# A change to a kernel

A Trainium2 kernel in raw Bass. Each change is traced through the code before it is run; then its result is given, and at the end why.

## The inputs

From the reference program:

~~~python
D_MODEL = 1024
BATCH = 1
SEQ = 2048
DEPTH = 1
DEC_BATCH = 8
DEC_SEQ = 8
PAST_LEN = 16384
PAGE_SIZE = 128
MIX_W = D_MODEL
N_HEADS_ATT = 8
N_KV_HEADS = 2
HEAD_DIM_ATT = 64
GQA_GROUP = N_HEADS_ATT // N_KV_HEADS
ATT_W = N_HEADS_ATT * HEAD_DIM_ATT
WINDOW = 128
ATT_BLOCK = WINDOW
NUM_BUCKETS = 32
MAX_DISTANCE = 128
N_HEADS_MLSTM = 4
DV_MLSTM = (MIX_W - ATT_W) // N_HEADS_MLSTM
DK_MLSTM = DV_MLSTM // 2
MLSTM_W = N_HEADS_MLSTM * DV_MLSTM
MLSTM_CHUNK = 64
D_FF = 4 * D_MODEL
EPS = 1e-6
SPLIT_SIZES = (ATT_W, N_KV_HEADS * HEAD_DIM_ATT, N_KV_HEADS * HEAD_DIM_ATT,
               N_HEADS_MLSTM * DK_MLSTM, N_HEADS_MLSTM * DK_MLSTM, MLSTM_W, MLSTM_W,
               2 * N_HEADS_MLSTM)
IN_COLS = sum(SPLIT_SIZES)
kernel_name = 'hymba_swa_sink_mlstm_decode_step'
_drawn_inputs = setup_inputs
def setup_inputs(seed: int = 0) -> dict:
    key = jax.random.key(seed)
    ks = jax.random.split(key, 24)
    f32 = jnp.float32
    nrm = lambda k, shape, scale: scale * jax.random.normal(k, shape, f32)
    win_cache = min(WINDOW, PAST_LEN)
    return {
        'x_prompt': nrm(ks[0], (BATCH, SEQ, D_MODEL), 1.0),
        'x_sample': nrm(ks[1], (DEC_BATCH, DEC_SEQ, D_MODEL), 1.0),
        'cache_k_win': nrm(ks[2], (DEPTH, DEC_BATCH, win_cache, N_KV_HEADS, HEAD_DIM_ATT), 1.0),
        'cache_v_win': nrm(ks[3], (DEPTH, DEC_BATCH, win_cache, N_KV_HEADS, HEAD_DIM_ATT), 1.0),
        'state_C': nrm(ks[4], (DEPTH, DEC_BATCH, N_HEADS_MLSTM, DK_MLSTM, DV_MLSTM), 0.3),
        'state_n': nrm(ks[5], (DEPTH, DEC_BATCH, N_HEADS_MLSTM, DK_MLSTM), 0.3),
        'state_m': 1.0 + nrm(ks[6], (DEPTH, DEC_BATCH, N_HEADS_MLSTM), 0.5),
        'rel_bias': nrm(ks[7], (NUM_BUCKETS, N_HEADS_ATT), 0.5),
        'norm_mix': 1.0 + nrm(ks[8], (DEPTH, D_MODEL), 0.02),
        'w_in': nrm(ks[9], (DEPTH, D_MODEL, IN_COLS), D_MODEL ** -0.5),
        'b_gates': jnp.concatenate([nrm(ks[10], (DEPTH, N_HEADS_MLSTM), 0.1),
                                    3.0 + nrm(ks[11], (DEPTH, N_HEADS_MLSTM), 0.1)], axis=-1),
        'attn_sinks': nrm(ks[12], (DEPTH, N_HEADS_ATT), 0.5),
        'norm_attn_out': 1.0 + nrm(ks[13], (DEPTH, ATT_W), 0.02),
        'norm_mlstm_out': 1.0 + nrm(ks[14], (DEPTH, MLSTM_W), 0.02),
        'w_out': nrm(ks[15], (DEPTH, MIX_W, D_MODEL), MIX_W ** -0.5),
        'norm_mlp': 1.0 + nrm(ks[16], (DEPTH, D_MODEL), 0.02),
        'w_up': nrm(ks[17], (DEPTH, D_MODEL, D_FF), D_MODEL ** -0.5),
        'w_down': nrm(ks[18], (DEPTH, D_FF, D_MODEL), D_FF ** -0.5),
        'norm_final': 1.0 + nrm(ks[19], (D_MODEL,), 0.02),
    }
def setup_inputs(seed=0):
    import zlib
    import numpy as np
    out = dict(_drawn_inputs(seed))
    spreads = {}
    factors = {'attn_sinks': 8.0,
     'norm_attn_out': 5.334,
     'norm_mlstm_out': 5.588,
     'norm_mlp': 3.784,
     'norm_final': 2.839}
    for name, (base, spread) in spreads.items():
        noise = np.random.default_rng([zlib.crc32(name.encode()), seed]).standard_normal(out[name].shape)
        drawn = base * np.exp(spread * noise) if base else spread * noise
        out[name] = __import__('jax').numpy.asarray(drawn.astype(out[name].dtype))
    for name, factor in factors.items():
        out[name] = (out[name] * factor).astype(out[name].dtype)
    return out
~~~

## The kernel

This version passes the check below. Parts that the changes do not touch are left out, as marked.

~~~python
import math
from contextlib import ExitStack
import concourse.bass as bass
from concourse import mybir
F32 = mybir.dt.float32
F32R = mybir.dt.float32r
ALU = mybir.AluOpType
ACT = mybir.ActivationFunctionType
AX_X = mybir.AxisListType.X
P = 128
D = 1024
KT = D // P
SEQ = 2048
DECB, DECT = 8, 8
NS = DECB * DECT
H, KVH, DH = 8, 2, 64
GQ = H // KVH
WIN = 128
HM, DK, DV = 4, 64, 128
FF = 4 * D
NBUCKET = 32
EPS = 1e-6
LEAST = -3e38
MASKED = -1e30
# ... lines 25 to 28 left out
BLK = TQ // P
# ... lines 30 to 65 left out
    def __init__(self, sem, per, first=0, extra=0):
        self.sem, self.per, self.first, self.extra = sem, per, first, extra
        self.n = 0
    def at(self, q, n):
        v = q * self.per + n + self.first + (self.extra if q > QI else 0)
        assert not isinstance(v, int) or v > 0
        return v
# ... lines 73 to 94 left out
def hymba_layer(nc, x_prompt, x_sample, cache_k_win, cache_v_win, state_C, state_n, state_m, rel_bias,
# ... lines 96 to 100 left out
    with ctx:
        def sb(name, shape, dt=F32, where=ctx):
            return where.enter_context(nc.sbuf_tensor(name, shape, dt))
        raw = [sb(f"w_raw{s}", [P, WMAX // 2]) for s in range(RAW)]
        w_hi = [sb(f"w_hi{b}", [P, WMAX], F32R) for b in range(UNIT_BUFS)]
        w_lo = [sb(f"w_lo{b}", [P, WMAX], F32R) for b in range(UNIT_BUFS)]
        a_hi = sb("a_hi", [P, KT, TMAX], F32R)
        a_lo = sb("a_lo", [P, KT, TMAX], F32R)
        x1 = sb("x1", [P, BLK + 1, D])
        square = sb("square", [P, 5, P])
        ident, triu, ntriu, cmask, ones = (square[:, i, :] for i in range(5))
        bias = sb("bias", [P, H, 2 * P])
        g_mlp = sb("g_mlp", [P, D])
        gains = sb("gains", [P, 2, KT])
        g_final = sb("g_final", [P, D])
        nsink = sb("nsink", [P, H])
        sink = sb("sink", [P, H])
        bgate = sb("bgate", [P, 2 * HM])
        kk = sb("kk", [P, 2, P + TMAX])
        vv = sb("vv", [P, BLK + 2, KVH, DH + 1])
        Cst = sb("Cst", [P, 2, 2, DV + 1])
        mp = sb("mp", [HM, BLK + 1])
        wide = sb("wide", [P, H, 2 * P])
        PT = sb("PT", [P, 4, 4 * P])
# ... lines 125 to 131 stand in the diff
        knew = sb("knew", [NS, KVH * DH])
        ms = sb("ms", [HM, 2, DECB])
        sinkc = sb("sinkc", [P, 4])
        nsinkc = sb("nsinkc", [P, 4])
        phase = ExitStack()
        zT = sb("zT", [P, 8, TMAX], where=phase)
        vm = sb("vm", [P, BLK, HM, DV + 1], where=phase)
        om = sb("om", [P, BLK, HM * DV], where=phase)
        DT = sb("DT", [P, HM, P], where=phase)
        ST = sb("ST", [P, HM, P], where=phase)
        ib = sb("ib", [P, 2, P], where=phase)
        qI = sb("qI", [P, 2, P], where=phase)
        kw = sb("kw", [P, HM, DK], where=phase)
        hm = sb("hm", [P, HM, DV], where=phase)
        og = sb("og", [P, HM, DV], where=phase)
        Mrow, grow, brow, Mrel = (t[0:HM, :, :] for t in (DT, ST, hm, og))
        both = sb("both", [P, 2, 4 * P], where=phase)
        ogain, osq = both[:, 0, :], both[:, 1, :]
        osum = sb("osum", [P, NS], where=phase)
        vms = sb("vms", [NS, HM, DV + 1], where=phase)
        oms = sb("oms", [NS, HM, DV], where=phase)
        phase.close()
        phase = ExitStack()
        u_hi = [sb(f"u_hi{b}", [P, 4, TMAX], F32R, phase) for b in range(2)]
        u_lo = [sb(f"u_lo{b}", [P, 4, TMAX], F32R, phase) for b in range(2)]
        relu = sb("relu", [P, 2, TMAX], where=phase)
        usq = sb("usq", [P, 2, TMAX], where=phase)
        phase.close()
        eps_col = st[:, 146:147]
        srow = Mline[0:HM, 0:5 * NS].rearrange("p (i t) -> p i t", i=5)
        def flat(t):
            return t[(slice(None),) * len(t.shape)].rearrange("p a b c -> p (a b c)" if len(t.shape) == 4 else "p a b -> p (a b)")
        s_p = flat(wide)[:, 0:768].rearrange("p (n k) -> p n k", n=4)
        ones_col = vv[:, :, :, DH]
        s_pt = flat(PT)[:, 0:1024].rearrange("p (n k) -> p n k", n=4)
        kwm = flat(PT)[:, 1024:2048].rearrange("p (b c) -> p b c", b=4)
# ... lines 168 to 182 left out
        zs = slice(TQ, TMAX)
        ps = [ctx.enter_context(nc.psum_tensor(f"ps{b}", [P, 512], F32)) for b in range(8)]
        bias_line = nc.dram_tensor("bias_line", [H, 3 * P], F32, kind="Internal").ap()
        bias_dram = nc.dram_tensor("bias_rows", [H, P, 3 * P], F32, kind="Internal").ap()
        def signal(name, per, first=0, extra=0):
            return Signal(ctx.enter_context(nc.semaphore(name)), per, first, extra)
# ... lines 189 to 231 left out
        m_out, m_add, ib_ok, d_ok = signal("m_out", BLK), signal("m_add", BLK), signal("ib_ok", BLK), signal("d_ok", BLK)
        s_out, s_ok = signal("s_out", BLK), signal("s_ok", BLK)
        k_out, kw_ok = signal("k_out", BLK), signal("kw_ok", BLK)
# ... lines 235 to 241 stand in the diff
         s_p_ok, s_ptout, s_ptv, s_pta, s_o, s_os, s_on, s_osq, s_osum, s_oss, s_kwm, s_c, s_cok, s_new, s_res, s_nst, s_gread,
         s_mix_vec, s_mix_act, s_split, s_nin, s_nout, s_ncopy) = (
            signal("s_" + n, 0) for n in (
                "in bias0 ck msk cs rows rowsok rrows cols ccols kout kok sout nmax sum "
# ... lines 246 to 271 left out
        def _(sp):
            sp.dma_start(square[:, :, :], c_square).then_inc(first_in.sem, 16)
# ... lines 274 to 353 left out
        def ahead(j):
            return P, j % 2, slice(j * P, (j + 1) * P)
        def ahead_stats(b, k):
            return st[:, 224 + 4 * k + 2 * b:226 + 4 * k + 2 * b]
        def sx_stat(k):
            return st[0:NS, 148 + k:149 + k]
        def sink_share(j):
            return st[:, 72 + 8 * (j % 2):80 + 8 * (j % 2)]
        def values_at(g):
            return ps[7 - g][:, 0:GQ * (DH + 1)].rearrange("p (h e) -> p h e", h=GQ)
        def tmp_tile(n):
            return PT[:, n % 2, :]
        @block.gpsimd
        def _(pool):
            pool.wait_ge(bias_vec.sem, bias_vec.at(0, 1))
            pool.dma_start(bias_line, bias_by_distance).then_inc(bias_moved.sem, 16)
            pool.wait_ge(bias_moved.sem, bias_moved.at(0, 16))
            pool.dma_start(bias_dram, bias_line.unsqueeze(1).broadcast_to([H, P, 3 * P])).then_inc(bias_moved.sem, 16)
# ... lines 372 to 381 left out
                        src = bass.AP(attn_sinks.tensor, n // 2 * GQ, [[1, GQ], [0, DECT], [1, 1]])
                        pool.dma_start(sinkc[b4 * 32:(b4 + 1) * 32, n:n + 1], src).then_inc(s_in.sem, 16)
            def lines(q):
# ... lines 385 to 392 stand in the diff
            pool.wait_ge(h_sq.sem, h_sq.at(QI, BLK))
            pool.memset(s_bias, MASKED).then_inc(s_bias0.sem, 1)
            with nc.allow_non_contiguous_dma("n, and short rows of the bias"):
                for h in range(H):
                    g, par = h // GQ, h % 2
                    pool.dma_start(qs[g * DH:(g + 1) * DH, :, h % GQ, :], zT[par * DH:(par + 1) * DH, h // 2, zs].rearrange("p (b t) -> p b t", b=DECB)).then_inc(s_in.sem, 16)
                pool.wait_ge(s_bias0.sem, s_bias0.at(0, 1))
                W3 = 3 * P
                for g in range(KVH):
                    for half in range(2):
                        for b4 in range(4):
                            rs = slice(b4 * 32, (b4 + 1) * 32)
                            at = g * GQ * P * W3 + P - 1
                            src = bass.AP(bias_dram.tensor, at, [[P * W3, GQ], [W3 - 1, DECT], [1, P]])
                            pool.dma_start(s_bias[rs, 2 * g + half, 0:P], src).then_inc(s_in.sem, 16)
                            src = bass.AP(bias_dram.tensor, at + P, [[P * W3, GQ], [W3 - 1, DECT], [1, DECT]])
                            c = P + (half * 4 + b4) * DECT
                            pool.dma_start(s_bias[rs, 2 * g + half, c:c + DECT], src).then_inc(s_in.sem, 16)
# ... lines 411 to 417 left out
                for par in range(2):
                    rs = slice(par * DK, (par + 1) * DK)
                    pool.dma_start(Cs[rs, :, 0:DV], state_C[0].rearrange("b h d e -> (b h) d e").rearrange("(n g) d e -> g d n e", g=2)[par]).then_inc(s_cs.sem, 16)
# ... lines 421 to 424 left out
                pool.dma_start(vwin_sample[0, :, WIN - DECT:WIN], vv[0:NS, BLK + 1, :, 0:DH]).then_inc(fin_out.sem, 16)
                pool.wait_ge(s_os.sem, s_os.at(0, 1))
                for g in range(KVH):
                    pool.dma_start(osn[(1 - g) * DH:(2 - g) * DH, 2 * g:2 * g + 2, :], osg[g * DH:(g + 1) * DH, 1 - g:GQ:2, :]).then_inc(s_on.sem, 16)
# ... lines 429 to 431 left out
                for par in range(2):
                    rs = slice(par * DK, (par + 1) * DK)
                    pool.dma_start(C_sample[0].rearrange("b h d e -> (b h) d e").rearrange("(n g) d e -> g d n e", g=2)[par], Cs[rs, :, 0:DV]).then_inc(s_res.sem, 16)
# ... lines 435 to 445 left out
            pool.dma_start(kwin_prompt[0, 0].rearrange("t g d -> t (g d)"), kwin[:, :]).then_inc(fin_out.sem, 16)
            pool.dma_start(vwin_prompt[0, 0], vv[:, BLK, :, 0:DH]).then_inc(fin_out.sem, 16)
# ... lines 448 to 451 left out
        def _(eng):
# ... lines 453 to 493 left out
            def square_tile(q, last, n):
                NT = BLK + 1 if last else BLK
                R = NS if n == BLK else P
# ... lines 497 to 501 left out
            def high_tile(q, n):
                R = NS if n == BLK else P
# ... lines 504 to 515 left out
            def final_square(q, n):
                NT = BLK + 1
                R = NS if n == BLK else P
# ... lines 519 to 523 left out
            def store_y(q, j, src):
                R = NS if j == BLK else P
# ... lines 526 to 555 left out
            def high_ahead(q, b):
                for j in (2 * b, 2 * b + 1):
                    R, _, cs = ahead(j)
                    for m in range(2):
                        eng.wait_ge(nx_gained.sem, nx_gained.at(q, 2 * j + m + 1))
                        eng.activation(a_hi[:, 4 * m:4 * m + 4, cs], tmp_tile(m)[:, 0:4 * R].rearrange("p (k t) -> p k t", k=4), ACT.Copy).then_inc(nx_high.sem, 1)
# ... lines 562 to 571 left out
            def quarter(q, last):
# ... lines 573 to 584 left out
                for u in range(U_T):
# ... lines 586 to 601 left out
                    if 4 in FM_TILES[u]:
                        for g in range(2):
                            eng.wait_ge(fm_read.sem, fm_read.at(q, 5 * NNI))
                            eng.dma_start(kk[g * DH:(g + 1) * DH, 1, P:P + TQ], kk[(1 - g) * DH:(2 - g) * DH, 0, P:P + TQ]).then_inc(swapped.sem, 16)
# ... lines 606 to 624 left out
                for j in range(BLK):
                    cs = slice(j * P, (j + 1) * P)
                    for h in range(H):
                        if h % GQ == 0:
                            eng.wait_ge(negmax.sem, negmax.at(q, 2 * j + h // GQ + 1))
                        own = wide[:, h, :] if q or j else wide[:, h, P:2 * P]
                        exp(own, own, bias=st[:, 64 + h:65 + h]).then_inc(exp_ok.sem, 1)
# ... lines 632 to 652 left out
                for j in range(BLK):
                    cs = slice(j * P, (j + 1) * P)
                    high_part(q, j + 1, a_hi[:, 0:4, cs], zT[:, 0:4, cs])
                o, plan = 0, o_plan(last)
                for j in range(BLK):
                    eng.wait_ge(m_out.sem, m_out.at(q, j + 1))
                    if j:
                        eng.wait_ge(qi_ok.sem, qi_ok.at(q, j))
                    if j > 1:
                        eng.wait_ge(c_ok.sem, c_ok.at(q, j - 1))
                    for par in range(2):
                        rs = slice(par * DK, (par + 1) * DK)
                        src = ps[4][rs, :].rearrange("p (i g t) -> p g i t", g=2, i=2)[:, par]
                        exp(ib[rs, :, :], src)
                        ins = exp(st[rs, 116 + 2 * (j % 2):118 + 2 * (j % 2)], src[:, :, P - 1])
                    ins.then_inc(ib_ok.sem, 1)
                    if j == 0:
                        guess_rsqrt(q, 1, st[:, 96:96 + BLK], st[:, 104:104 + BLK])
                    eng.wait_ge(m_add.sem, m_add.at(q, j + 1))
                    eng.wait_ge(c_cols.sem, c_cols.at(q, 3))
                    for h in range(HM):
                        ins = exp(DT[:, h, :], DT[:, h, :], bias=cols[:, 1, j, h:h + 1])
# ... lines 675 to 773 left out
            def sample_act(step):
# ... lines 775 to 779 left out
                elif step == "columns":
                    eng.wait_ge(s_cols.sem, s_cols.at(0, 1))
# ... lines 782 to 786 left out
                    for par in range(2):
                        rs = slice(par * DK, (par + 1) * DK)
# ... lines 789 to 841 left out
        def _(eng):
# ... lines 843 to 849 left out
            def tt(out, a, b, op):
                return eng.tensor_tensor(out, a, b, op)
            def refine(q, n, v, y, out, tmp, ready=None):
# ... lines 853 to 862 left out
                eng.tensor_scalar(tmp, tmp, -0.5, 1.5, ALU.mult, ALU.add).then_inc(vec.sem, 1)
# ... lines 864 to 869 left out
            def scale_tile(q, n, sq, root):
                R = NS if n == BLK else P
                v, y, tmp, out = (st[0:R, c + n:c + n + 1] for c in (8, 16, 140, 132))
                eng.wait_ge(ssq.sem, ssq.at(q, sq))
                eng.tensor_scalar(v, st[0:R, n:n + 1], 1.0 / D, EPS, ALU.mult, ALU.add).then_inc(vec.sem, 1)
# ... lines 875 to 882 left out
                eng.scalar_tensor_tensor(out, tmp, 1.5, y, ALU.add, ALU.mult).then_inc(vec.sem, 1)
                eng.wait_ge(vec.sem, vec.next(q))
            def norm_tile(q, last, n):
                R = NS if n == BLK else P
# ... lines 887 to 890 left out
            def low_tile(q, n):
                R = NS if n == BLK else P
# ... lines 893 to 896 left out
            def final_norm(q):
                eng.wait_ge(ssq.sem, ssq.at(q, 2 * BLK))
                eng.tensor_scalar(st[:, 8:8 + BLK], st[:, 0:BLK], 1.0 / D, EPS, ALU.mult, ALU.add).then_inc(var.sem, 1)
# ... lines 900 to 903 left out
            def final_tile(q, n):
                R = NS if n == BLK else P
# ... lines 906 to 916 left out
            def gates(q, R, tiles, absd):
                nt = tiles.stop - tiles.start
                tt(gz[0:R, tiles, :], gz[0:R, tiles, :], bgate[0:R, :].unsqueeze(1).broadcast_to([R, nt, 2 * HM]), ALU.add).then_inc(vec.sem, 1)
# ... lines 920 to 940 left out
            def stabilise(q, n, w, before, buffers, rel, out, ready):
# ... lines 942 to 950 left out
                tt(out(64), grow, Mrow[:, :, w - 1:w].broadcast_to([HM, n, w]), ALU.subtract).then_inc(ready.sem, 1)
# ... lines 952 to 959 left out
            def stabilise(q, n, w, before, buffers, rel, out, ready):
# ... lines 961 to 969 left out
                tt(out(64), grow, Mrow[:, :, w - 1:w].broadcast_to([HM, n, w]), ALU.subtract).then_inc(ready.sem, 1)
# ... lines 971 to 973 left out
            def running_max(q):
# ... lines 975 to 977 left out
                for j in range(BLK):
                    eng.scalar_tensor_tensor(mp[:, j + 1:j + 2], Mrow[:, j, P - 1:P], mp[:, j:j + 1], brow[:, j, P - 1:P], ALU.max, ALU.add).then_inc(vec.sem, 1)
# ... lines 980 to 982 left out
            def sample_vec(step):
# ... lines 984 to 992 left out
                if step == "maximum":
# ... lines 994 to 1001 left out
                    tt(ms[:, 1, :], buffers[0][:, :, w - 1], buffers[2][:, :, w - 1], ALU.add).then_inc(s_rrows.sem, 1)
# ... lines 1003 to 1008 left out
                elif step == "scores":
                    eng.wait_ge(s_sout.sem, s_sout.at(0, 1))
                    for m in range(4):
                        at = m % 2 * 256
                        eng.tensor_tensor_reduce(s_p[:, m, :], ps[2 + m // 2][:, at:at + 192], s_bias[:, m, :], 1.0, LEAST, ALU.add, ALU.max, st[:, 124 + m:125 + m]).then_inc(vec.sem, 1)
# ... lines 1014 to 1017 left out
                    tt(st[:, 80:84], st[:, 64:68], sinkc[:, :], ALU.add).then_inc(s_esa.sem, 1)
                    eng.wait_ge(s_ib.sem, s_ib.at(0, 1))
                    tt(DT[0:NS, :, 0:NS], ps[4][0:NS, 0:HM * NS].rearrange("p (h t) -> p h t", h=HM), smask[:, 0, :].unsqueeze(1).broadcast_to([NS, HM, NS]), ALU.add).then_inc(s_dadd.sem, 1)
# ... lines 1021 to 1028 left out
                    tt(kw[0:NS, :, :], ps[6][0:NS, 128:384].rearrange("p (h d) -> p h d", h=HM), cols[0:NS, 2, 0, :].unsqueeze(2).broadcast_to([NS, HM, DK]), ALU.mult).then_inc(s_kw.sem, 1)
# ... lines 1030 to 1032 left out
                    for par in range(2):
                        own = lambda t: t[0:NS, :, 0:NS].rearrange("p (i r) t -> p r i t", r=2)[:, par]
# ... lines 1035 to 1038 left out
                    tt(st[:, 88:92], st[:, 72:76], st[:, 80:84], ALU.add).then_inc(vec.sem, 1)
# ... lines 1040 to 1052 left out
                elif step == "heads":
# ... lines 1054 to 1065 left out
                    tt(og[0:NS, :, :], oms[:, :, :], st[0:NS, 112:116].unsqueeze(2).broadcast_to([NS, HM, DV]), ALU.mult).then_inc(vec.sem, 1)
# ... lines 1067 to 1073 left out
                    for g in range(KVH):
                        rs = slice(g * DH, (g + 1) * DH)
# ... lines 1076 to 1085 left out
                elif step == "mix":
                    eng.wait_ge(s_hsq.sem, s_hsq.at(0, 1))
                    eng.tensor_reduce(st[0:NS, 100:104], og[0:NS, :, :], AX_X, ALU.add).then_inc(vec.sem, 1)
                    eng.wait_ge(vec.sem, vec.next(q))
                    eng.tensor_scalar(st[0:NS, 104:108], st[0:NS, 100:104], 1.0 / DV, EPS, ALU.mult, ALU.add).then_inc(s_mix_vec.sem, 1)
                    eng.wait_ge(s_osq.sem, s_osq.at(0, 1))
                    eng.tensor_reduce(osum[:, 0:NS], osq[:, 0:4 * NS].rearrange("p (i t) -> p t i", i=4), AX_X, ALU.add).then_inc(s_osum.sem, 1)
                    tt(og_att, osn, gains[:, 1, 0:4].unsqueeze(2).broadcast_to([P, 4, NS]), ALU.mult).then_inc(s_mix_vec.sem, 1)
                elif step == "scales":
# ... lines 1095 to 1097 left out
                    eng.tensor_scalar(st[0:NS, 96:97], ps[7][0:NS, 0:1], 1.0 / (H * DH), EPS, ALU.mult, ALU.add).then_inc(s_mix_vec.sem, 1)
                    eng.wait_ge(s_mix_vec.sem, s_mix_vec.at(0, 1))
                    refine(q, 1, st[0:NS, 104:108], st[0:NS, 108:112], st[0:NS, 108:112], st[0:NS, 140:144], s_mix_act)
                    tt(hm[0:NS, :, :], hm[0:NS, :, :], st[0:NS, 108:112].unsqueeze(2).broadcast_to([NS, HM, DV]), ALU.mult).then_inc(s_hn.sem, 1)
# ... lines 1102 to 1105 left out
                elif step == "last":
                    eng.wait_ge(s_hout.sem, s_hout.at(0, 1))
                    tt(og_mem, ps[6][:, 0:4 * NS].rearrange("p (k t) -> p k t", k=4), gains[:, 1, 4:8].unsqueeze(2).broadcast_to([P, 4, NS]), ALU.mult).then_inc(s_mix_vec.sem, 1)
                    eng.wait_ge(s_mix_act.sem, s_mix_act.at(0, 4))
                    tt(a_lo[:, 4:8, zs], og_mem, a_hi[:, 4:8, zs].bitcast(F32), ALU.subtract).then_inc(s_split.sem, 1)
            def scale_ahead(q, b):
                eng.wait_ge(nx_ssq.sem, nx_ssq.at(q, 2 * b + 2))
                eng.tensor_scalar(ahead_stats(b, 1), ahead_stats(b, 0), 1.0 / D, EPS, ALU.mult, ALU.add).then_inc(nx_var.sem, 1)
# ... lines 1114 to 1121 left out
                eng.scalar_tensor_tensor(y, tmp, 1.5, y, ALU.add, ALU.mult).then_inc(nx_vec.sem, 1)
# ... lines 1123 to 1129 left out
            def take_ahead(q, b):
                def low(n):
                    j, m = divmod(n, 2)
                    _, _, cs = ahead(j)
                    eng.wait_ge(nx_high.sem, nx_high.at(q, n + 1))
                    tt(a_lo[:, 4 * m:4 * m + 4, cs], tmp_tile(m).rearrange("p (k t) -> p k t", k=4), a_hi[:, 4 * m:4 * m + 4, cs].bitcast(F32), ALU.subtract).then_inc(nx_split.sem, 1)
# ... lines 1136 to 1144 left out
            def sample_scale():
                eng.wait_ge(sx_act.sem, sx_act.at(0, SX_SSQ))
                eng.tensor_scalar(sx_stat(1), sx_stat(0), 1.0 / D, EPS, ALU.mult, ALU.add).then_inc(sx_vec.sem, 1)
# ... lines 1148 to 1155 left out
                eng.scalar_tensor_tensor(y, tmp, 1.5, y, ALU.add, ALU.mult).then_inc(sx_vec.sem, 1)
# ... lines 1157 to 1170 left out
            def score_max(q, j):
                if j:
                    eng.wait_ge(pt_out.sem, pt_out.at(q, 4 * j))
                for h in range(H):
# ... lines 1175 to 1178 left out
                    if q or j:
                        eng.tensor_tensor_reduce(wide[:, h, :], ps[b][:, at:at + 2 * P], bias[:, h, :], 1.0, LEAST, ALU.add, ALU.max, mx).then_inc(sc_read.sem, 1)
                    else:
                        eng.tensor_tensor_reduce(wide[:, h, P:2 * P], ps[b][:, at + P:at + 2 * P], bias[:, h, P:2 * P], 1.0, LEAST, ALU.add, ALU.max, mx).then_inc(sc_read.sem, 1)
# ... lines 1183 to 1188 left out
                tt(sink_share(j), st[:, 64:72], sink[:, :], ALU.add).then_inc(es_arg.sem, 1)
            def divide(q, j):
# ... lines 1191 to 1193 left out
                for g in range(KVH):
                    eng.wait_ge(o_out.sem, o_out.at(q, 2 * j + g + 1))
                    tt(den[:, g, :], values_at(g)[:, :, DH], es[:, g, :], ALU.add).then_inc(den_ok.sem, 1)
# ... lines 1197 to 1202 left out
                on = ogain[:, :].rearrange("p (g h d) -> p g h d", g=KVH, h=GQ)
                for g in range(KVH):
                    ins = tt(on[:, g], values_at(g)[:, :, 0:DH], den[:, g, :].unsqueeze(2).broadcast_to([P, GQ, DH]), ALU.mult)
# ... lines 1206 to 1212 left out
            def take_values(q, j):
                eng.wait_ge(on_out.sem, on_out.at(q, j + 1))
                tt(zT[:, 0:4, j * P:(j + 1) * P], ps[7][:, :].rearrange("p (i t) -> p i t", i=4), gains[:, 1, 0:4].unsqueeze(2).broadcast_to([P, 4, P]), ALU.mult).then_inc(gained.sem, 1)
            def relate(q, j):
                eng.wait_ge(m_out.sem, m_out.at(q, j + 1))
                eng.wait_ge(ib_ok.sem, ib_ok.at(q, j + 1))
                tt(DT[:, :, :], ps[4][:, :].rearrange("p (h t) -> p h t", h=HM), cmask.unsqueeze(1).broadcast_to([P, HM, P]), ALU.add).then_inc(m_add.sem, 1)
                if j:
                    eng.wait_ge(n_out.sem, n_out.at(q, j))
                tt(qI[:, :, :], zT[:, 4:6, j * P:(j + 1) * P], ib[:, :, :], ALU.mult).then_inc(qi_ok.sem, 1)
            def weigh(q, j):
                eng.wait_ge(s_out.sem, s_out.at(q, j + 1))
                eng.wait_ge(d_ok.sem, d_ok.at(q, j + 1))
                for par in range(2):
                    own = lambda t: t[:, :, :].rearrange("p (i r) t -> p r i t", r=2)[:, par]
                    ins = tt(own(ST), ps[5 + 2 * par][:, 0:2 * P].rearrange("p (i t) -> p i t", i=2), own(DT), ALU.mult)
                ins.then_inc(s_ok.sem, 1)
                eng.wait_ge(s_ok.sem, s_ok.at(q, j + 1))
            def heads(q, j):
# ... lines 1232 to 1245 left out
                tt(og[:, :, :], om4, st[:, 112:116].unsqueeze(2).broadcast_to([P, HM, DV]), ALU.mult).then_inc(vec.sem, 1)
# ... lines 1247 to 1250 left out
            def update_state(q, j):
                eng.wait_ge(c_out.sem, c_out.at(q, j + 1))
                for i in range(2):
                    at = 116 + 2 * (j % 2) + i
                    for par in range(2):
                        rs = slice(par * DK, (par + 1) * DK)
# ... lines 1257 to 1262 left out
            def gain_heads(q, NT, j):
# ... lines 1264 to 1266 left out
                tt(og4, ps[2 + j % 2][:, :].rearrange("p (i t) -> p i t", i=4), gains[:, 1, 4:8].unsqueeze(2).broadcast_to([P, 4, P]), ALU.mult).then_inc(gained.sem, 1)
            def low_heads(q, NT, j):
                cs = slice(j * P, (j + 1) * P)
                eng.wait_ge(gained.sem, gained.at(q, BLK + j + 1))
                low_part(q, BLK + j + 1, a_lo[:, 4:8, cs], ogain[:, :].rearrange("p (k t) -> p k t", k=4), a_hi[:, 4:8, cs])
            def quarter(q, last):
# ... lines 1273 to 1306 left out
                def op_step(o):
# ... lines 1308 to 1317 left out
                    if i < 2:
                        eng.scalar_tensor_tensor(xs, src, st[0:R, 24 + j:25 + j], xs, ALU.mult, ALU.add).then_inc(op_read.sem, 1)
                    else:
                        if o == 2 * NT:
                            eng.wait_ge(op_read.sem, op_read.at(q, o))
                        tt(xs, src, xs, ALU.add).then_inc(op_read.sem, 1)
# ... lines 1324 to 1380 left out
                eng.tensor_scalar(st[:, 96:96 + BLK], st[:, 100:100 + BLK], 1.0 / (H * DH), EPS, ALU.mult, ALU.add).then_inc(var.sem, 1)
                eng.wait_ge(gained.sem, gained.at(q, BLK))
                for j in range(BLK):
                    cs = slice(j * P, (j + 1) * P)
# ... lines 1385 to 1390 left out
                for j in range(BLK):
# ... lines 1392 to 1397 left out
                    tt(kw[:, :, :], ps[6][:, 0:HM * DK].rearrange("p (h d) -> p h d", h=HM), cols[:, 2, j, :].unsqueeze(2).broadcast_to([P, HM, DK]), ALU.mult).then_inc(kw_ok.sem, 1)
                    if j == BLK - 1:
                        eng.wait_ge(h_sq.sem, h_sq.at(q, BLK - 1))
                        eng.tensor_scalar(st[:, 176:188], st[:, 160:172], 1.0 / DV, EPS, ALU.mult, ALU.add).then_inc(var.sem, 1)
# ... lines 1402 to 1423 left out
                eng.tensor_scalar(st[:, 188:192], st[:, 172:176], 1.0 / DV, EPS, ALU.mult, ALU.add).then_inc(var.sem, 1)
# ... lines 1425 to 1427 left out
                if last:
# ... lines 1429 to 1438 left out
                    eng.tensor_copy(kwin[:, :], ps[6][:, 0:P]).then_inc(kwin_vec.sem, 1)
# ... lines 1440 to 1479 left out
                def step(kind, c, half, u, i):
# ... lines 1481 to 1509 left out
                    else:
                        eng.wait_ge(dn_read.sem, dn_read.at(q, 2 * NT * c))
                        for n, (j, R) in enumerate(tiles):
# ... lines 1513 to 1515 left out
                            tt(xs, xs, ps[4 + n % 4][0:R, :], ALU.add).then_inc(dn_read.sem, 1)
# ... lines 1517 to 1528 left out
            for t, v in ((mp, 0.0), (Cst, 0.0), (kk, 0.0), (vv, 0.0), (rows, 0.0), (st, 1.0), (gz, 0.0)):
                eng.memset(t[(slice(None),) * len(t.shape)], v).then_inc(setup.sem, 1)
# ... lines 1531 to 1534 left out
            eng.memset(bias[NBUCKET:NBUCKET + 1, 4, 0:H], MASKED).then_inc(setup.sem, 1)
# ... lines 1536 to 1553 left out
        def _(eng):
# ... lines 1555 to 1570 left out
            def turn(q, n):
                R = NS if n == BLK else P
# ... lines 1573 to 1597 left out
            def scores(q, j):
                cs = slice(j * P, (j + 1) * P)
                eng.wait_ge(pt_vec.sem, pt_vec.at(q, 2 * j))
                eng.wait_ge(pt_act.sem, pt_act.at(q, 2 * j))
                for h in range(H):
                    g, par = h // GQ, h % 2
                    rs = slice(par * DH, (par + 1) * DH)
# ... lines 1605 to 1608 left out
            def turn_probs(q, j):
                for b in range(4):
                    g, half = b // 2, b % 2
                    eng.wait_ge(exp_ok.sem, exp_ok.at(q, H * j + GQ * (g + 1)))
                    for hh in range(GQ):
                        ins = eng.transpose(ps[turned_at(b)][:, hh * P:(hh + 1) * P], wide[:, GQ * g + hh, half * P:(half + 1) * P], ident[:, :])
                    ins.then_inc(pt_out.sem, 1)
            def values(q, j):
# ... lines 1617 to 1620 left out
                for g in range(KVH):
# ... lines 1622 to 1625 left out
            def turn_values(q, j):
                eng.wait_ge(on_ok.sem, on_ok.at(q, j + 1))
                for i in range(4):
                    ins = eng.transpose(ps[7][:, i * P:(i + 1) * P], ogain[:, i * P:(i + 1) * P], ident[:, :])
                ins.then_inc(on_out.sem, 1)
            def relate(q, NT, j):
                cs = slice(j * P, (j + 1) * P)
                if j:
                    eng.wait_ge(m_add.sem, m_add.at(q, j))
# ... lines 1635 to 1643 stand in the diff
                    ins = eng.matmul(ps[5 + 2 * par][:, i * P:(i + 1) * P], zT[rs, 6 + i, cs], zT[rs, 4 + i, cs], start=True, stop=True)
                ins.then_inc(s_out.sem, 1)
            def turn_keys(q, j):
                if j:
                    eng.wait_ge(c_ok.sem, c_ok.at(q, j))
                else:
                    eng.wait_ge(on_ok.sem, on_ok.at(q, BLK))
                for i in range(2):
                    ins = eng.transpose(ps[6][:, i * P:(i + 1) * P], zT[:, 6 + i, j * P:(j + 1) * P], ident[:, :])
# ... lines 1653 to 1666 left out
            def state_sums(q, j):
                eng.wait_ge(kw_ok.sem, kw_ok.at(q, j + 1))
                for h in range(HM):
                    i, par = h // 2, h % 2
                    ins = eng.matmul(ps[6][par * DK:(par + 1) * DK, i * (DV + 1):(i + 1) * (DV + 1)], kw[:, h, :], vm[:, j, h, :], start=True, stop=True)
                ins.then_inc(c_out.sem, 1)
            def turn_heads(q, NT, j):
# ... lines 1674 to 1677 left out
                for h in range(HM):
                    ins = eng.transpose(ps[2 + j % 2][:, h * P:(h + 1) * P], om[:, j, h * DV:(h + 1) * DV], ident[:, :])
                ins.then_inc(h_out.sem, 1)
            def sample_pe(o):
                if o == 0:
                    eng.wait_ge(dn_read.sem, dn_read.at(QM, 0))
                    eng.wait_ge(s_msk.sem, s_msk.at(0, 16 * 2))
                    eng.transpose(ps[6][:, 0:2 * DECB], n_in, ident[0:2 * DECB, 0:2 * DECB]).then_inc(s_nin.sem, 1)
                    out = ps[4][0:HM, 0:NS]
                    eng.matmul(out, gz[0:NS, BLK, 0:HM], ident[0:NS, 0:NS], start=True, stop=False)
                    eng.matmul(out, lf[0:NS, BLK, :], smask[:, 2, :], start=False, stop=True)
                    eng.matmul(ps[5][0:HM, 0:NS], lf[0:NS, BLK, :], smask[:, 1, :], start=True, stop=True).then_inc(s_rows.sem, 1)
                    eng.wait_ge(s_ck.sem, s_ck.at(0, 16))
                    for b in range(DECB):
                        ins = eng.transpose(ps[2 + b // 4][:, (b % 4) * P:(b % 4 + 1) * P], ck[:, b, :], ident[:, :])
                    ins.then_inc(s_kout.sem, 1)
                elif o == 1:
                    eng.wait_ge(s_rowsok.sem, s_rowsok.at(0, 1))
                    eng.transpose(ps[6][0:NS, 0:96], rows[:, 0, 0:NS], ident[0:96, 0:96]).then_inc(s_cols.sem, 1)
                    for h in range(HM):
                        ins = eng.matmul(ps[4][:, h * NS:(h + 1) * NS], ident[0:HM, h:h + 1].broadcast_to([HM, P]), srow[:, 4, :], start=True, stop=True)
                    ins.then_inc(s_mout.sem, 1)
                    eng.wait_ge(s_kok.sem, s_kok.at(0, 1))
                    eng.wait_ge(s_in.sem, s_in.at(0, S_IN))
                    for half in range(2):
                        for g in range(KVH):
                            rs = slice(g * DH, (g + 1) * DH)
                            bank, at = ps[2 + g], half * 256
                            for b4 in range(4):
                                b = half * 4 + b4
                                eng.matmul(bank[b4 * 32:(b4 + 1) * 32, at:at + P], qs[rs, b, :, :].rearrange("p h t -> p (h t)"), ckT[rs, b, :], start=True, stop=True)
                                ins = eng.matmul(bank[b4 * 32:(b4 + 1) * 32, at + P:at + P + NS], qs[rs, b, :, :].rearrange("p h t -> p (h t)"), kk[rs, 0, P + TQ:P + TMAX], start=True, stop=True)
                    ins.then_inc(s_sout.sem, 1)
                    for h in range(HM):
                        i, par = h // 2, h % 2
                        rs = slice(par * DK, (par + 1) * DK)
                        ins = eng.matmul(ps[5 + 2 * par][0:NS, i * NS:(i + 1) * NS], zT[rs, 6 + i, zs], zT[rs, 4 + i, zs], start=True, stop=True)
                    ins.then_inc(s_tout.sem, 1)
                elif o == 2:
                    eng.wait_ge(s_ccols.sem, s_ccols.at(0, 3))
                    for i in range(2):
                        eng.transpose(ps[6][0:NS, P + i * P:P + (i + 1) * P], zT[:, 6 + i, zs], ident[:, :])
                    eng.transpose(ps[6][0:NS, 3 * P:4 * P], kk[:, 0, P + TQ:P + TMAX], ident[:, :]).then_inc(s_k2.sem, 1)
                elif o in (3, 4):
# ... lines 1722 to 1733 left out
                    for par in range(2):
                        rs = slice(par * DK, (par + 1) * DK)
# ... lines 1736 to 1746 left out
                    else:
                        eng.wait_ge(s_ptv.sem, s_ptv.at(0, 1))
                        eng.wait_ge(s_pta.sem, s_pta.at(0, 1))
                        for g in range(KVH):
                            rs = slice(g * DH, (g + 1) * DH)
# ... lines 1752 to 1770 left out
                elif o == 7:
                    eng.wait_ge(s_cok.sem, s_cok.at(0, DECB))
                    eng.transpose(ps[6][0:2 * DECB, 0:P], Cs[:, :, DV], ident[:, :]).then_inc(s_nout.sem, 1)
                    eng.wait_ge(s_osum.sem, s_osum.at(0, 1))
                    eng.wait_ge(s_h.sem, s_h.at(0, 1))
                    eng.matmul(ps[7][0:NS, 0:1], osum[:, 0:NS], ones[:, 0:1], start=True, stop=True).then_inc(s_oss.sem, 1)
# ... lines 1777 to 1782 left out
            def quarter(q, last):
# ... lines 1784 to 1846 left out
                for j in range(BLK):
# ... lines 1848 to 1850 left out
                    if j == 0:
                        eng.wait_ge(lf_ok.sem, lf_ok.at(q, 1))
                        for i in range(BLK):
                            eng.transpose(ps[6][0:HM, i * P:(i + 1) * P], gz[:, i, 0:HM], ident[:, :])
                            ins = eng.matmul(ps[7][0:HM, i * P:(i + 1) * P], lf[:, i, :], triu[:, :], start=True, stop=True)
# ... lines 1856 to 1865 left out
                        eng.wait_ge(g_read.sem, g_read.at(q, 1))
                    values(q, j)
                    if j == BLK - 1:
                        tm_step(o + 2)
                    o += 3
                eng.wait_ge(r_rows.sem, r_rows.at(q, 1))
                for i in range(BLK):
                    ins = eng.transpose(ps[0][:, i * 96:(i + 1) * 96], rows[:, i, :], ident[0:96, 0:96])
                ins.then_inc(g_cols.sem, 1)
                for o in range(o, 4 * NTI):
                    tm_step(o)
                turn_values(q, BLK - 1)
                eng.wait_ge(c_cols.sem, c_cols.at(q, 3))
                eng.wait_ge(tm_read.sem, tm_read.at(q, 4 * NTI))
                relate(q, NT, 0)
# ... lines 1881 to 1895 left out
                if last:
# ... lines 1897 to 1902 left out
                    eng.transpose(ps[6][:, 0:P], kk[:, 0, TQ:TQ + P], ident[:, :]).then_inc(kwin_ps.sem, 1)
# ... lines 1904 to 1988 left out
_OUTS = [(1, SEQ, D), (DECB, DECT, D), (1, 1, WIN, KVH, DH), (1, 1, WIN, KVH, DH), (1, 1, HM, DK, DV),
         (1, 1, HM, DK), (1, 1, HM), (1, DECB, WIN, KVH, DH), (1, DECB, WIN, KVH, DH),
         (1, DECB, HM, DK, DV), (1, DECB, HM, DK), (1, DECB, HM)]
def constants():
    import numpy as np
    i = np.arange(P)
    square = np.zeros((P, 5, P), np.float32)
    square[:, 0] = i[:, None] == i[None, :]
    square[:, 1] = i[:, None] <= i[None, :]
    square[:, 2] = -square[:, 1]
    square[:, 3] = np.where(i[:, None] <= i[None, :], 0.0, MASKED)
    square[:, 4] = 1.0
    bucket = np.zeros((NBUCKET + 1, 3 * P), np.float32)
    exact = NBUCKET // 2
    for n in range(3 * P):
        d = 2 * P - 1 - n
        if not 0 <= d <= WIN:
            row = NBUCKET
        elif d < exact:
            row = d
        else:
            row = min(exact + int(math.log(d / exact) / math.log(128 / exact) * (NBUCKET - exact)), NBUCKET - 1)
        bucket[row, n] = 1.0
    s = np.arange(NS)
    same = s[:, None] // DECT == s[None, :] // DECT
    causal = same & (s[:, None] <= s[None, :])
    sample = np.zeros((NS, 200), np.float32)
    sample[:, 0:64] = np.where(causal, 0.0, MASKED)
    sample[:, 64:128] = causal
    sample[:, 128:192] = -sample[:, 64:128]
    sample[:, 192:200] = s[:, None] // DECT == np.arange(DECB)[None, :]
    return {"c_square": square, "c_bucket": bucket, "c_sample": sample}
# ... lines 2021 to 2036 left out
~~~

## The check

Each version is built for the chip and then run in the instruction-level simulator with its race detector on. The run must end, and the outputs must be finite and agree with the reference within bounds. A version can fail by a data race, a semaphore race, a deadlock, NaN or inf, wrong values, a read of memory that it has not written, or a refusal by the build. The simulator fills memory that was never written with NaN and refuses most reads of bytes that still belong to an earlier tile. The race detector takes semaphore waits and drains, with what follows from them, as order. Queue order serves between TensorE's matmuls and transposes, except in the row-tile case below; on another engine it does not order a compute instruction's write after an earlier compute instruction's read, whatever the distance. It also counts as data races, when nothing orders them, two engines on one PSUM bank and 32-partition quadrant, reads included; two matmuls from different row tiles of one tiling mode into one bank and quadrant; and two Pool instructions in which different Q7 cores both read or both write the same 16 partitions, the cores being counted from each operand's start partition. A wait on an engine's compute instruction covers its earlier compute instructions. Most reads of SBUF or PSUM bytes last written under another tensor's name are refused, padding included.

## Change 1, to the kernel above

~~~diff
--- before.py
+++ after.py
@@ -125,7 +125,7 @@
         st = sb("st", [P, 240])
         rows = sb("rows", [96, BLK, P])
         kwin = sb("kwin", [P, KVH * DH])
-        Mline = sb("Mline", [3 * 32 + 1, HM * P])
+        Mline = sb("Mline", [3 * 32 + 1, BLK * P])
         gz = sb("gz", [P, BLK + 1, 2 * HM])
         lf = sb("lf", [P, BLK + 1, HM])
         cols = sb("cols", [P, 3, BLK, HM])
@@ -235,7 +235,7 @@
         qi_ok, n_out = signal("qi_ok", BLK), signal("n_out", BLK)
         c_out, c_ok = signal("c_out", BLK), signal("c_ok", BLK, 1)
         h_ok, h_sq, hn_ok, h_out = signal("h_ok", BLK), signal("h_sq", BLK), signal("hn_ok", BLK), signal("h_out", BLK)
-        m_line = signal("m_line", 16 * BLK)
+        m_line = signal("m_line", 16 * HM)
         carried = signal("carried", 2, 1)
         (s_in, s_bias0, s_ck, s_msk, s_cs, s_rows, s_rowsok, s_rrows, s_cols, s_ccols, s_kout, s_kok, s_sout, s_nmax, s_sum,
          s_esa, s_esok, s_mout, s_ib, s_dadd, s_d, s_tout, s_k2, s_st, s_q, s_kw, s_h, s_hsq, s_hn, s_hout,
@@ -385,8 +385,8 @@
                 pool.wait_ge(r_rows.sem, r_rows.at(q, 1))
                 if q:
                     pool.wait_ge(m_out.sem, m_out.at(q, 0))
-                for j in range(BLK):
-                    pool.dma_start(Mline[32 * j:32 * j + 1, :].rearrange("p (h t) -> p h t", h=HM), Mrel[:, j, :]).then_inc(m_line.sem, 16)
+                for h in range(HM):
+                    pool.dma_start(Mline[32 * h:32 * h + 1, :].rearrange("p (j t) -> p j t", j=BLK), Mrel[h:h + 1, :, :]).then_inc(m_line.sem, 16)
             for q in range(QM):
                 lines(q)
             pool.wait_ge(split.sem, split.at(QI, 2 * BLK))
@@ -1635,9 +1635,11 @@
                     eng.wait_ge(s_ok.sem, s_ok.at(q, j))
                 else:
                     eng.wait_ge(gained.sem, gained.at(q, BLK))
-                    eng.wait_ge(m_line.sem, m_line.at(q, 16 * BLK))
-                row = slice(32 * j, 32 * j + 1)
-                eng.matmul(ps[4][:, :], ones[row, :], Mline[row, :], start=True, stop=True).then_inc(m_out.sem, 1)
+                    eng.wait_ge(m_line.sem, m_line.at(q, 16 * HM))
+                for h in range(HM):
+                    row = slice(32 * h, 32 * h + 1)
+                    ins = eng.matmul(ps[4][:, h * P:(h + 1) * P], ones[row, :], Mline[row, cs], start=True, stop=True)
+                ins.then_inc(m_out.sem, 1)
                 for h in range(HM):
                     i, par = h // 2, h % 2
                     rs = slice(par * DK, (par + 1) * DK)
~~~

### Trace

1. The diff, hunk by hunk.
- Hunk 1: the free size of `Mline` goes from `HM * P` to `BLK * P`; it keeps 97 partitions. `srow` aliases it.
- Hunk 2: `m_line` has a per-quarter count of `16 * HM` instead of `16 * BLK`.
- Hunk 3: the Pool DMAs in `lines(q)` loop over heads. The destination is partition `32*h` of `Mline`, the source `Mrel[h:h+1, :, :]` (alias of `og`).
- Hunk 4: in the TensorE `relate`, the wait on `m_line` is recounted. One matmul over all of `ps[4]` becomes four, each 128 columns wide, with operands at partition `32*h`. `m_out` moves to the last of the four.

2. The value of `BLK`. The line defining `TQ` is left out. `Mrow, grow, brow, Mrel = (t[0:HM, :, :] for t in (DT, ST, hm, og))` have shape [4, HM, 128] and are indexed as `Mrel[:, j, :]` for j below `BLK`, so `BLK` is at most 4. The line `tensor_scalar(st[:, 176:188], st[:, 160:172], ...)` covers 12 columns at `j == BLK - 1`, and `st[:, 172:176]` covers 4 more: 16 = 4 blocks × 4 heads. So `BLK` = 4 = `HM`, and `TQ` = 512.

3. Does `Mline` change size? `BLK * P` = 512 = `HM * P`, which is 2048 bytes per partition before and after. `srow = Mline[0:HM, 0:5 * NS]` needs 320 columns, within 512. No space or bound changes.

4. Do the semaphore counts still meet? `per` = 16 × 4 = 64. Each `lines(q)` issues four DMAs with `.then_inc(m_line.sem, 16)`, 64 in all. The wait `m_line.at(q, 16 * HM)` gives 64 at q = 0, 128 at q = 1, 192 at q = 2 and 256 at q = 3. These are full sums over all DMAs of the quarter.

Could DMAs of quarter q+1 fill the count early? They are issued behind `pool.wait_ge(m_out.sem, m_out.at(q + 1, 0))`, value 4(q+1), reached only by the last `relate` of quarter q, which TensorE issues after its `m_line` wait has passed. The count cannot be met by the wrong increments.

`m_out` still rises once per `relate`, since `ins.then_inc(m_out.sem, 1)` stands outside the loop over h, so `signal("m_out", BLK)` holds.

5. Are the new DMAs well formed? The source `Mrel[h:h + 1, :, :]` is partition h of `og`, shape [1, 4, 128], with dim 1 being the block j. The destination is partition 0, 32, 64 or 96, viewed as `p (j t) -> p j t` with j = 4, shape [1, 4, 128]. Partition 96 is the last of 97. Both sides take the partition from dim 0 and stay inside the row. Both are fp32, so nothing is cast. The four DMAs together read the same bytes of `og` as before (partitions 0 to 3, all 512 columns), behind the same `pool.wait_ge(r_rows.sem, r_rows.at(q, 1))`. They write the same four rows of `Mline`, so every byte later read is written.

6. Is the overwrite of `Mline` in the next quarter ordered after the reads? The reads are now the four matmuls of each `relate`. The increment is on the fourth. The Trainium skill, "TensorE: Matmul & The Clock Gate", states that matmuls start and end in program order even across tiles, and the check takes a wait on a compute instruction as covering that engine's earlier compute instructions. The line `pool.wait_ge(m_out.sem, m_out.at(q, 0))` closes this.

7. Do the values match? Before: `Mline[32j, h*128 + t]` = `Mrel[h, j, t]`, and the matmul with `ones[row, :]` put that into `ps[4][p, h*128 + t]` for every p. After: `Mline[32h, j*128 + t]` = `Mrel[h, j, t]`, and `Mline[row, cs]` with `cs` = j*128 to (j+1)*128 lands in `ps[4][:, h*128:(h+1)*128]`. For j = 0, h = 3: partition 96, columns 0:128, into columns 384:512. For j = 3, h = 0: partition 0, columns 384:512, into columns 0:128. The content is the same.

Each matmul has `start=True, stop=True`. It clears written-bits over the bank but overwrites only its own columns, and nothing accumulates, so the earlier columns keep their data.

8. Are the operands legal? `ones[row, :]` is [1, 128] and `Mline[row, cs]` is [1, 128]; both start at the same partition, one of 0, 32, 64, 96, which are the permitted row positions. The output is 128 partitions × 128 fp32 columns inside one bank, starting at partition 0. `ones` is `square[:, 4, :]`, loaded on all 128 partitions by the DMA of `c_square`. The printed lines give the build nothing to refuse.

9. Do the four matmuls conflict with one another? Run `relate(0, NT, 0)` by hand:
- h = 0: row tile at 0, `ps[4][:, 0:128]`
- h = 1: row tile at 32, `ps[4][:, 128:256]`
- h = 2: row tile at 64, `ps[4][:, 256:384]`
- h = 3: row tile at 96, `ps[4][:, 384:512]`

`ps[4]` is [128, 512] fp32, one 2 KiB bank, and every output spans all four quadrants. All four have K = 1 and M = 128, so they share one tiling mode. Between them in the loop stands no `wait_ge` and no drain; the only increment is on the last.

The Trainium skill, "PSUM — Partial Sum Buffer", states that different row tiles cannot access one bank at the same time, that software must synchronise them, and that two such writes into one bank and quadrant raise a collision. Disjoint columns do not help. The check counts this pair as a data race, and queue order does not serve across row tiles.

10. How was this avoided before? The old code also changed row tile, by j, but once per `relate`, and each call for j ≥ 1 begins with `eng.wait_ge(m_add.sem, m_add.at(q, j))`. `m_add` is raised by the VectorE `tt` that waited on `m_out.at(q, j)`, so the earlier matmul had completed. The new loop puts four row tiles between two such waits. The score matmuls just below keep their two row tiles apart by bank, `ps[5 + 2 * par]`; the new ones all use bank 4.

11. The remaining readers. ScalarE waits `m_out.at(q, j + 1)` before `exp(ib[rs, :, :], src)`, and VectorE waits on `m_out` and `ib_ok` before reading `ps[4]`. Both waits cover all four matmuls. The next `relate` writes `ps[4]` after `m_add`, which follows `ib_ok`. The following matmuls go to banks 5 and 7 and do not touch bank 4.

12. Weighing. Sizes, counts, DMA shapes and values hold. One fault stands: the unordered matmuls from row tiles 0, 32, 64 and 96 into bank 4, present on every schedule and first met at h = 0 and h = 1 of `relate(0, NT, 0)`. No earlier fault appears in the printed lines. The run is expected to fail with a PSUM bank data race.

Verdict before the run: it fails with a data race (chance of passing: 3 in 100).

### Result

The version failed with a data race.

~~~text
PsumBankConflict: PSUM bank conflict (core 0): PE WRITE(ps4) and the earlier PE WRITE(ps4) both use PSUM bank 4, partitions 0-31, and nothing orders them: the earlier instruction is PE instruction #830 and engine PE is only synchronized with PE instructions through #829. PSUM collision: two Tensor Engine matmuls from different row tiles (stationary operands at SBUF partitions 0 and 32, tiling mode 32x128) write the same PSUM bank quadrant (partitions 0-127 and 0-127) without ordering. The PE array runs different row tiles of one tiling mode concurrently; on trn2 this is NRT error 1004 (PSUM_COLLISION) at 4 or more fp32 columns per matmul and silently wrong sums at 1-2 columns.
Prior Instruction I-10314 :  PE Matmult wait:S[m_line]>=64 out=[dt.float32@ps4_set:[[512, 128], [1, 128]]] in=[dt.float32@Mline_set:[[512, 1], [1, 128]], dt.float32@square_set+512:[[640, 1], [1, 128]]] start_tensor_calc=True stop_tensor_calc=True tile_size=(32, 128) tile_position=(0, 0) 
Current Instruction I-10315 :  PE Matmult out=[dt.float32@ps4_set+128:[[512, 128], [1, 128]]] in=[dt.float32@Mline_set+16384:[[512, 1], [1, 128]], dt.float32@square_set+20992:[[640, 1], [1, 128]]] start_tensor_calc=True stop_tensor_calc=True tile_size=(32, 128) tile_position=(32, 0) 
~~~

## Trying a fix

Step 9 found this fault: PE #830 is the h = 0 matmul (row tile 0, `ps[4]` columns 0:128), and I-10315 is h = 1 (row tile 32, columns 128:256). The build has no semaphore left for waits between heads, so all four must share one row tile.

~~~diff
--- before.py
+++ after.py
@@ -387,5 +387,5 @@
                     pool.wait_ge(m_out.sem, m_out.at(q, 0))
                 for h in range(HM):
-                    pool.dma_start(Mline[32 * h:32 * h + 1, :].rearrange("p (j t) -> p j t", j=BLK), Mrel[h:h + 1, :, :]).then_inc(m_line.sem, 16)
+                    pool.dma_start(Mline[h:h + 1, :].rearrange("p (j t) -> p j t", j=BLK), Mrel[h:h + 1, :, :]).then_inc(m_line.sem, 16)
             for q in range(QM):
                 lines(q)
@@ -1638,6 +1638,5 @@
                     eng.wait_ge(m_line.sem, m_line.at(q, 16 * HM))
                 for h in range(HM):
-                    row = slice(32 * h, 32 * h + 1)
-                    ins = eng.matmul(ps[4][:, h * P:(h + 1) * P], ones[row, :], Mline[row, cs], start=True, stop=True)
+                    ins = eng.matmul(ps[4][:, h * P:(h + 1) * P], ident[0:HM, h:h + 1].broadcast_to([HM, P]), Mline[0:HM, cs], start=True, stop=True)
                 ins.then_inc(m_out.sem, 1)
                 for h in range(HM):
~~~

All four matmuls now start at partition 0, where queue order serves. Column h of `ident` picks head h from four finite rows, the form the `s_mout` matmuls already use, so values and counts stay. The new risk is `srow`, which now shares partitions 1 to 3 as well as 0 with these rows. Partition 0 was already shared and read for every block, so its ordering likely covers the others. Chance of passing: 88 in 100.

The patched version passed the check.

The run confirms the cure: all four matmuls start at partition 0, where queue order serves. Values and the new sharing of partitions 1 to 3 with `srow` passed too; the patched version was not run on a chip. "all four must share one row tile" is false, since by the rule separate banks (whether any are free is not printed), a drain, or waits between the heads on `m_out`, if every head's matmul raised it, would also serve, and no printed line shows "no semaphore left". Given up is the 32-partition spacing of the heads. The `srow` ordering was a guess at left-out lines.

## Why change 1 failed

The rule that decides is in the Trainium skill, "PSUM — Partial Sum Buffer": different row tiles of one tiling mode may not write one bank and quadrant unordered, whatever the columns. Before the change, one such matmul per `relate` and, for j ≥ 1, the `m_add` wait protected `ps[4]`.

A chip would be harmed: at 128 columns per matmul, message and page give error 1004 (not run on a chip).

The trace in hindsight. The forecast of the trace was right, by the right cause. Steps 9 and 10 decided it, and step 12 named the pair that was reported.

Step 2 inferred `BLK` = 4 with the defining lines left out; the message settles it, as the row of `Mline` is 512 elements, 4 × 128. The first wait value of step 4, 64, is the one that the run shows. Step 8's legal operands are confirmed by the build going through. The failing run stopped at the conflict, before the value check of step 7; the patched version passed that check with the same layout by head and block, on partitions 0 to 3 instead of 0, 32, 64 and 96. The trace named no second fault, and the run of the patched version showed none.

To carry over. When one matmul is split into several whose operands start at different 32-partition positions, list the row position and PSUM bank of each. Two row tiles of one tiling mode into one bank and quadrant must not be left unordered: a semaphore wait or a drain between them, separate banks or quadrants, or operands moved to one row tile serve; across row tiles, disjoint columns and queue order do not serve.
